# A change to a kernel

A Trainium2 kernel in raw Bass. Each change is traced through the code before it is run; then its result is given, and at the end why.

## The inputs

From the reference program:

~~~python
D_MODEL = 2048
BATCH = 1
SEQ = 256
DEPTH = 1
CHUNK = 64
WINDOW = 128
WINDOW_CHUNKS = WINDOW // CHUNK
ATTN_WIDTH = D_MODEL // 2
ATTN_HEAD_DIM = 64
ATTN_HEADS = ATTN_WIDTH // ATTN_HEAD_DIM
ATTN_KV_HEADS = max(1, ATTN_HEADS // 8)
ATTN_KV_WIDTH = ATTN_KV_HEADS * ATTN_HEAD_DIM
RET_WIDTH = D_MODEL - ATTN_WIDTH
RET_HEADS = 4
RET_HEAD_DIM = RET_WIDTH // RET_HEADS
D_MIX = ATTN_WIDTH + RET_WIDTH
D_FF = ((8 * D_MODEL // 3 + 255) // 256) * 256
ROPE_BASE = 10000.0
EPS = 1e-6
IN_SPLITS = (ATTN_WIDTH, ATTN_KV_WIDTH, ATTN_KV_WIDTH, RET_WIDTH, RET_WIDTH, RET_WIDTH, RET_WIDTH)
D_IN = sum(IN_SPLITS)
kernel_name = 'hybrid_swa_sink_retention_macaron'
_drawn_inputs = setup_inputs
def setup_inputs(seed: int = 0) -> dict:
    key = jax.random.key(seed)
    ks = jax.random.split(key, 16)
    def normal(k, shape, scale):
        return jax.random.normal(k, shape, jnp.float32) * scale
    return {
        'x': normal(ks[0], (BATCH, SEQ, D_MODEL), 1.0),
        'norm_ffn1_w': 1.0 + normal(ks[1], (DEPTH, D_MODEL), 0.02),
        'ffn1_w_gate': normal(ks[2], (DEPTH, D_MODEL, D_FF), D_MODEL ** -0.5),
        'ffn1_w_up': normal(ks[3], (DEPTH, D_MODEL, D_FF), D_MODEL ** -0.5),
        'ffn1_w_down': normal(ks[4], (DEPTH, D_FF, D_MODEL), D_FF ** -0.5),
        'norm_mix_w': 1.0 + normal(ks[5], (DEPTH, D_MODEL), 0.02),
        'w_in': normal(ks[6], (DEPTH, D_MODEL, D_IN), D_MODEL ** -0.5),
        'attn_sinks': normal(ks[7], (DEPTH, ATTN_HEADS), 1.0),
        'ret_gn_w': 1.0 + normal(ks[8], (DEPTH, RET_WIDTH), 0.02),
        'w_out': normal(ks[9], (DEPTH, D_MIX, D_MODEL), D_MIX ** -0.5),
        'norm_ffn2_w': 1.0 + normal(ks[10], (DEPTH, D_MODEL), 0.02),
        'ffn2_w_gate': normal(ks[11], (DEPTH, D_MODEL, D_FF), D_MODEL ** -0.5),
        'ffn2_w_up': normal(ks[12], (DEPTH, D_MODEL, D_FF), D_MODEL ** -0.5),
        'ffn2_w_down': normal(ks[13], (DEPTH, D_FF, D_MODEL), D_FF ** -0.5),
        'norm_final_w': 1.0 + normal(ks[14], (D_MODEL,), 0.02),
    }
def setup_inputs(seed=0):
    import zlib
    import numpy as np
    out = dict(_drawn_inputs(seed))
    spreads = {}
    factors = {'norm_ffn1_w': 5.322,
     'norm_mix_w': 3.399,
     'attn_sinks': 171.817,
     'ret_gn_w': 64.432,
     'norm_ffn2_w': 32.869,
     'norm_final_w': 21.64}
    for name, (base, spread) in spreads.items():
        noise = np.random.default_rng([zlib.crc32(name.encode()), seed]).standard_normal(out[name].shape)
        drawn = base * np.exp(spread * noise) if base else spread * noise
        out[name] = __import__('jax').numpy.asarray(drawn.astype(out[name].dtype))
    for name, factor in factors.items():
        out[name] = (out[name] * factor).astype(out[name].dtype)
    return out
~~~

## The kernel

This version passes the check below. Parts that the changes do not touch are left out, as marked.

~~~python
from contextlib import ExitStack
import numpy as np
import concourse.bass as bass
from concourse import mybir
P = 128
D = 2048
SEQ = 256
T = SEQ // P
KT = D // P
F = 5632
W = 512
NF = F // W
ND = D // W
D_IN = 5376
NI = 1 + D_IN // W
W_LAST = D_IN % W
CH = 64
HD = 64
KV = 2
QUAD = 4
NQ = 16 // QUAD
RH = 4
RD = 256
A_K, A_V, A_Q, R_Q, R_V, R_G = 0, 128, 256, 1280, 3328, 4352
EPS = 1e-6
RAW = 4
LEAD = 4
HALF = 2 * W
G_FFN = [0, 3 * NF + NI + 4]
G_IN = 3 * NF
G_OUT = G_IN + NI
HALVES = 8 * (G_FFN[1] + 3 * NF)
X_FFN = [2, 2 + 4 * NF + 8]
X_OUT = 2 + 4 * NF
FFN1, MIX, FFN2, FINAL = range(4)
PAIRS = KT // 2
HEAD_TURN = {5: (0, 3), 12: (3, 7), 13: (7, 11), 14: (11, 14), 15: (14, 16)}
LATE = 2
SQ = 32
TURNED = 8
FIRST_X = {20: (0, 3), 21: (3, 6), 22: (6, 9), 24: (9, 12), 25: (12, 15), 26: (15, 16)}
LAST_H = {16: (0, 5), 17: (5, 8), 18: (8, 12)}
EARLY = 4
SINGLE = 2 * EARLY
ALONE = 4
XT_PIECES = [(0, 1), (1, 2), (2, 4), (4, 6), (6, 8), (8, 10), (10, 12), (12, 16)]
XT_ON_ACT = 3
GATE_PIECES = [(0, 1), (1, 2), (2, 3), (3, 4), (4, 6), (6, 8), (8, 10), (10, 12), (12, 16)]
def piece_of(pieces, kt):
    return next(i for i, (a, b) in enumerate(pieces) if a <= kt < b)
def ends_slot(i):
    return GATE_PIECES[i][1] % 4 == 0
ALU = mybir.AluOpType
ACT = mybir.ActivationFunctionType
AX = mybir.AxisListType
# ... lines 56 to 58 left out
def build(nc, x_d, xT_d, g1, u1, d1, w_in, sinks_d, gn_d, w_out, g2, u2, d2, fw_d, ident_d, cos_d, sin_d,
          decay_d, out_d):
    ffn_w = [(g1, u1, d1), (g2, u2, d2)]
    with ExitStack() as ctx:
        def sb(name, shape, dt=F32, stack=ctx):
            return stack.enter_context(nc.sbuf_tensor(name, shape, dt))
        def sem(name):
            return ctx.enter_context(nc.semaphore(name))
# ... lines 67 to 71 left out
        sq = sb("sq", [P, 4, T, ND])
        ms = sb("ms", [P, 4, T])
        ms_eps = sb("ms_eps", [P, 4, T])
        rstd = sb("rstd", [P, 4, T])
        minus_half = sb("minus_half", [P, T])
        lmax = sb("lmax", [P, T * QUAD])
        neg_m = sb("neg_m", [P, T * QUAD])
        sink_m = sb("sink_m", [P, T * QUAD])
        sink_e = sb("sink_e", [P, T * QUAD])
        den = sb("den", [P, T * QUAD])
        den2 = sb("den2", [P, T * QUAD])
        rden = sb("rden", [P, T * QUAD])
        stats = sb("stats", [P, RH, T, 6])
        mv = sb("mv", [P, RH, T, 2])
        var_eps = sb("var_eps", [P, RH, T])
        gn_rstd = sb("gn_rstd", [P, RH, T])
        warm = sb("warm", [P, 2])
        sb("to_line", [P, 24])
        x = sb("x", [P, T, D])
        xT_hi = sb("xT_hi", [P, KT, SEQ], F32R)
        xT_lo = sb("xT_lo", [P, KT, SEQ], F32R)
        raw = sb("raw", [P, RAW, 4 * W])
        w_hi = sb("w_hi", [P, LEAD, 2, W], F32R)
        w_lo = sb("w_lo", [P, LEAD, 2, W], F32R)
        proj = sb("proj", [P, T, D_IN])
        cos = sb("cos", [P, T, RD // 2])
        sin = sb("sin", [P, T, RD // 2])
        junk = sb("junk", [P, T, W], BF16)
        decay = sb("decay", [P, RH, 3 * P])
        with ExitStack() as ffn:
            hT_hi = sb("hT_hi", [P, 4, SEQ], F32R, ffn)
            hT_lo = sb("hT_lo", [P, 4, SEQ], F32R, ffn)
            sg = sb("sg", [P, T, W], F32, ffn)
# ... lines 105 to 117 left out
        last_hT_hi, last_hT_lo = attT_hi[:, 0:4, :], attT_lo[:, 0:4, :]
# ... lines 119 to 132 left out
        ps = ctx.enter_context(nc.psum_tensor("ps", [P, 8, W], F32))
        B_GATE, B_UP, B_DOWN = 0, 2, 4
# ... lines 135 to 149 left out
        lo_ready = sem("lo_ready")
# ... lines 151 to 155 left out
        sq_ready = sem("sq_ready")
        ms_added = sem("ms_added")
        ms_ready = sem("ms_ready")
# ... lines 159 to 206 left out
        last_done = sem("last_done")
        x_final = sem("x_final")
        x_weighted = sem("x_weighted")
# ... lines 210 to 214 left out
        def place(t, hh):
            return (hh % 2) * QUAD + t * 2 + hh // 2
        def x_bank(norm, p):
            return (0, 1, 2, 3, 4, 5, 2, 3)[p]
        def f32(ap):
            return ap.bitcast(F32)
        def head_cols(hd):
            return proj[:, :, R_Q + 2 * RD * hd:R_Q + 2 * RD * (hd + 1)]
        def turned_head(hd):
            return head_cols(hd - 1) if hd else proj[:, :, 0:2 * RD]
        def rot_view(half, head):
            qk = proj[:, :, R_Q:R_V].rearrange("p t (h q d) -> p t q h d", q=2, h=RH)
            return qk[:, :, :, head, half * (RD // 2):(half + 1) * (RD // 2)]
        @block.sync
        def _(sp):
            def load(g, s, src, width=W):
                if not (isinstance(g, int) and g == 0):
                    sp.wait_ge(lo_ready, 8 * g + 2 * s - 6)
                dst = raw[:, s, :].rearrange("p (k c) -> p k c", k=4)[:, :, 0:width]
                sp.dma_start(dst, src).then_inc(raw_loaded[s], 16)
            def rows(w, r0, c0, width=W):
                return w[bass.ds(r0, 4 * P), bass.ds(c0, width)].rearrange("(k p) c -> p k c", p=P)
            def load_x(n):
                cols = slice(n * W, (n + 1) * W)
                sp.dma_start(x[:, :, cols], x_d.rearrange("(t p) c -> p t c", p=P)[:, :, cols]
                             ).then_inc(x_loaded[n], 16)
            def load_ffn_in(f, g, i, loaded=0):
                for part in range(2):
                    for s in range(4):
                        if 4 * part + s >= loaded:
                            load(g + part, s, rows(ffn_w[f][part], 4 * P * s, i * W))
                        if loaded and part == 1:
                            for n in {0: (0, 1), 1: (2,), 2: (3,)}.get(s, ()):
                                load_x(n)
            def load_ffn_down(f, g, i):
                for s in range(4):
                    load(g, s, rows(ffn_w[f][2], i * W, s * W))
# ... lines 252 to 266 left out
            def load_gate(i):
                kt0, kt1 = GATE_PIECES[i]
                s = kt0 // 4
                sp.dma_start(raw[:, s, (kt0 - 4 * s) * W:(kt1 - 4 * s) * W].rearrange("p (k c) -> p k c", k=kt1 - kt0),
                             g1[kt0 * P:kt1 * P, 0:W].rearrange("(k p) c -> p k c", p=P)
                             ).then_inc(raw_loaded[s] if ends_slot(i) else gate_piece_loaded[i], 16)
# ... lines 273 to 296 left out
            for n in range(ND - 1):
                sp.wait_ge(dve_out_ready, n + 1)
                sp.dma_start(ov[:, 1, n * W:(n + 1) * W], normed[:, 1, n * W:(n + 1) * W]).then_inc(stored, 16)
            sp.wait_ge(stored, 16 * T * ND)
        @block.tensor
        def _(pe):
            def half(g, k, a_hi, a_lo, kt, bank, first, last, width=W):
                pe.wait_ge(lo_ready, 8 * g + (k + 1))
                for j in range(2):
                    for t in range(T):
                        out = ps[:, bank + t, 0:width]
                        xh, xl = (a[:, kt + j, t * P:(t + 1) * P] for a in (a_hi, a_lo))
                        wh, wl = (w[:, k % LEAD, j, 0:width] for w in (w_hi, w_lo))
                        pe.matmul(out, xh, wh, start=first and j == 0, stop=False)
                        pe.matmul(out, xh, wl, start=False, stop=False)
                        mm = pe.matmul(out, xl, wh, start=False, stop=last and j == 1)
                mm.then_inc(half_used, 1)
            def early_half(k):
                outs = [ps[:, B_GATE + t, :] for t in range(T)]
                for j in range(2):
# ... lines 317 to 322 left out
                    for t in range(T):
                        pe.matmul(outs[t], xT_hi[:, kt, t * P:(t + 1) * P], w_hi[:, k % LEAD, j, :],
                                  start=kt == 0, stop=False)
                    pe.wait_ge((even_lo_ready, lo_ready)[j], k + 1)
                    for t in range(T):
                        pe.matmul(outs[t], xT_hi[:, kt, t * P:(t + 1) * P], w_lo[:, k % LEAD, j, :],
                                  start=False, stop=False)
                    pe.wait_ge((even_xT_lo_ready, xT_lo_ready)[j], k + 1)
                    for t in range(T):
                        mm = pe.matmul(outs[t], xT_lo[:, kt, t * P:(t + 1) * P], w_hi[:, k % LEAD, j, :],
                                       start=False, stop=False)
                mm.then_inc(half_used, 1)
            def turn(bank, col, src):
                return pe.transpose(ps[0:src.shape[1], bank, col:col + P], src, ident[:])
            def turn_x(norm, p):
# ... lines 338 to 350 left out
                for j in range(2):
                    for t in range(T):
                        kt = 2 * p + j
                        mm = turn(bank, j * SEQ + t * P, x[:, t, kt * P:(kt + 1) * P])
                mm.then_inc(xT_turned, 1)
            def wide(norm, g, bank):
                for k in range(8):
                    if norm == FFN1 and bank == B_GATE and k < EARLY:
                        early_half(k)
                        continue
                    if norm is not None and bank == B_GATE:
                        pe.wait_ge(xT_lo_ready, PAIRS * norm + k + 1)
                    half(g, k, xT_hi, xT_lo, 2 * k, bank, k == 0, k == 7)
                    if norm == FFN2 and bank == B_GATE and 2 <= k < 6:
                        turn_x(norm, k + 2)
            def down(f, g, i):
                pe.wait_ge(hT_lo_ready, 2 * (NF * f + i) + 2)
                for n in range(ND):
                    if n > 0:
                        pe.wait_ge(x_added, 4 * i + (X_FFN[f] + n - 1))
                    for u in range(2):
                        half(g, 2 * n + u, hT_hi, hT_lo, 2 * u, B_DOWN + 2 * (n % 2), u == 0, u == 1)
            def last_down(f, g):
# ... lines 374 to 377 left out
                    for u in range(2):
                        if n == 0:
                            pe.wait_ge(hT_lo_ready, 2 * (NF * f + i) + u + 1)
                        half(g, 2 * n + u, last_hT_hi, last_hT_lo, 2 * u, bank, u == 0, u == 1)
                    if f == 0 and n in (1, 2):
                        turn_x(MIX, 2 * n - 2)
                        turn_x(MIX, 2 * n - 1)
                if f == 0:
                    for p in (4, 5):
                        turn_x(MIX, p)
                    return
                for t in range(T):
                    for n in range(ND - LATE, ND):
                        if t == 0:
                            pe.wait_ge(x_added, 4 * i + (X_FFN[f] + n - 1))
                        for kt in range(4):
                            if t == 0 and kt % 2 == 0:
                                pe.wait_ge(lo_ready, 8 * g + 2 * n + kt // 2 + 1)
                            out = ps[:, B_DOWN + 2 * (n % 2) + t, :]
                            wh, wl = (w[:, (2 * n + kt // 2) % LEAD, kt % 2, :] for w in (w_hi, w_lo))
                            xh, xl = (a[:, kt, t * P:(t + 1) * P] for a in (last_hT_hi, last_hT_lo))
                            pe.matmul(out, xh, wh, start=kt == 0, stop=False)
                            pe.matmul(out, xh, wl, start=False, stop=False)
                            mm = pe.matmul(out, xl, wh, start=False, stop=kt == 3)
                        mm.then_inc(last_done, 1)
            def ffn(f):
                norm = (FFN1, FFN2)[f]
                wide(norm, G_FFN[f], B_GATE)
                wide(norm, G_FFN[f] + 1, B_UP)
                if f == 0:
                    pe.wait_ge(ident_loaded, 16)
                def step(i):
                    g = 3 * i + (G_FFN[f] - 1)
                    pe.wait_ge(silu_done, 2 * i + T * NF * f)
                    wide(None, g, B_GATE)
                    pe.wait_ge(h_ready, 2 * i + T * NF * f)
                    wide(None, g + 1, B_UP)
                    down(f, g + 2, i - 1)
                with pe.Fori(1, NF) as i:
                    step(i)
                last_down(f, G_FFN[f] + 3 * NF - 1)
            def logits(quad):
# ... lines 420 to 422 left out
                for t in range(T):
                    for pair in range(2):
                        for r in range(2):
                            for c in range(2):
                                n = CH if t == 0 and c == 0 else 2 * CH
                                c0 = (t * 2 + pair) * P
                                mm = pe.matmul(ps[c * CH:(c + 1) * CH, B_DOWN + 2 + r, c0:c0 + n],
                                               qT[r * HD:(r + 1) * HD, t, pair * P + c * CH:pair * P + (c + 1) * CH],
                                               kT[r * HD:(r + 1) * HD, t, c, 0:n], start=True, stop=True)
                mm.then_inc(logits_ready, 1)
            def weigh(quad):
                pe.wait_ge(probsT_ready, quad)
                pe.wait_ge(v_in_ready, quad)
                for t in range(T):
                    for c in range(2):
                        for r in range(2):
                            out = ps[r * HD:(r + 1) * HD, B_DOWN + 2, :].rearrange("p (k s) -> p k s", k=2)
                            heads = probsT_of[:, r * QUAD + t * 2:r * QUAD + t * 2 + 2, c * CH:(c + 1) * CH]
                            mm = pe.matmul(out[:, :, t * P + c * CH:t * P + (c + 1) * CH], v[:, t, c, :], heads,
                                           start=True, stop=True)
                mm.then_inc(pv_done, 1)
            def in_projection():
                def pair(i, quad=None):
                    for e in range(2):
                        pe.wait_ge(proj_ready, 2 * i + (e + 1))
                        for k in range(8):
# ... lines 449 to 456 left out
                            if quad is None and (e, k) == (1, 2):
                                pe.wait_ge(proj_ready, 2 + 1)
                                for g in range(KV):
                                    for t in range(T):
                                        mm = turn(B_DOWN, (g * T + t) * P,
                                                  proj[:, t, A_K + g * HD:A_K + (g + 1) * HD])
                                mm.then_inc(k_turned, 1)
                            if quad is not None and (e, k) == (0, 1):
                                pe.wait_ge(kT_ready, 6)
                                pe.wait_ge(q_in_ready, quad)
                                for t in range(T):
                                    for two in range(2):
                                        mm = turn(B_DOWN, (t * 2 + two) * P, q_in[:, t, two * P:(two + 1) * P])
                                mm.then_inc(q_turned, 1)
                            if quad is not None and (e, k) == (0, 3):
                                logits(quad)
# ... lines 473 to 480 left out
            def retention_start(hd):
                pe.wait_ge(rot, 6 * (hd + 1))
                pe.wait_ge(proj_ready, 2 + NI)
                for qk in range(2):
                    for dt in range(2):
                        for t in range(T):
                            c0 = qk * RD + dt * P
                            mm = turn(B_GATE + qk, dt * SEQ + t * P, head_cols(hd)[:, t, c0:c0 + P])
                mm.then_inc(rqk_turned, 1)
            def retention_scores(hd):
                if hd < RH - 1:
# ... lines 492 to 508 left out
            def retention_out(hd):
                pe.wait_ge(scores_ready, hd + 1)
                if hd:
                    pe.wait_ge(y_raw_ready, T * hd)
                for t in range(T):
                    for m in range(t + 1):
                        c0 = 2 * P * m + (t - m) * P
                        mm = pe.matmul(ps[:, B_UP + 1, t * RD:(t + 1) * RD], scores[:, c0:c0 + P],
                                       proj[:, m, R_V + hd * RD:R_V + (hd + 1) * RD], start=m == 0, stop=m == t)
                mm.then_inc(ret_done, 1)
            def retention_turn(hd):
                pe.wait_ge(y_ready, hd + 1)
                for k2 in range(2):
                    for t in range(T):
                        mm = turn(B_UP, k2 * SEQ + t * P, y[:, t, k2 * P:(k2 + 1) * P])
                mm.then_inc(y_turned, 1)
            def warm_up(products):
                for _ in range(products):
                    pe.matmul(ps[:, 0, :], junk[:, 0, 0:P], junk[:, 0, :], start=True, stop=True)
# ... lines 528 to 559 left out
        def _(act):
            def gate_wait(kt):
                i = piece_of(GATE_PIECES, kt)
                act.wait_ge(raw_loaded[kt // 4] if ends_slot(i) else gate_piece_loaded[i], 16)
            def split_single(kt):
                gate_wait(kt)
                act.activation(w_hi[:, kt // 2, kt % 2, :], raw[:, kt // 4, (kt % 4) * W:(kt % 4 + 1) * W],
                               ACT.Copy).then_inc((even_hi_ready, hi_ready)[kt % 2], 1)
            def xT_single(kt):
                act.wait_ge(xT_loaded[piece_of(XT_PIECES, kt)], 16)
                if kt == 1:
                    act.wait_ge(xT_loaded[0], 16)
                act.activation(xT_hi[:, kt, :], xT_raw[:, kt, :], ACT.Copy,
                               scale=norms_raw[:, kt:kt + 1]).then_inc((even_xT_hi_ready, xT_hi_ready)[kt % 2], 1)
# ... lines 574 to 586 left out
            def position(g, k, width=W):
                if not (isinstance(g, int) and 8 * g + k + LEAD >= HALVES):
                    split(g, k + LEAD, width)
            def xT(norm, p):
                if norm == FFN1:
                    act.wait_ge(xT_loaded[piece_of(XT_PIECES, 2 * p)], 16)
                elif norm == FFN2 and p < 2:
                    act.wait_ge(first_x_turned, 1)
                else:
                    act.wait_ge(xT_turned, p + 1 if norm == MIX else PAIRS + p - 1)
                for j in range(2):
                    kt = 2 * p + j
                    src = xT_raw[:, kt, :] if norm == FFN1 else ps[:, x_bank(norm, p), j * SEQ:(j + 1) * SEQ]
                    weight = norms_raw[:, kt:kt + 1] if norm == FFN1 else norms[:, norm, kt:kt + 1]
                    a = act.activation(xT_hi[:, kt, :], src, ACT.Copy, scale=weight)
                a.then_inc(xT_hi_ready, 1)
            def square(norm, n, t, count):
                if count > 1:
                    act.wait_ge(sq_ready, count - 1)
                act.activation(junk[:, count % 2, :], x[:, t, n * W:(n + 1) * W], ACT.Square,
                               accum_out=sq[:, norm, t, n:n + 1]).then_inc(sq_ready, 1)
            def squares(norm, n):
                if norm == FFN1:
                    act.wait_ge(x_loaded[n], 16)
                else:
                    act.wait_ge(x_added, {MIX: X_FFN[0] + 4 * (NF - 1), FFN2: X_OUT + 4,
                                          FINAL: X_FFN[1] + 4 * (NF - 1)}[norm] + n + 1)
                for t in range(T):
                    square(norm, n, t, T * (ND * norm + n) + t)
            def silu(f, g, i):
                act.wait_ge(half_used, 8 * g + 8)
                for t in range(T):
                    if not (isinstance(i, int) and f == 0):
                        act.wait_ge(h_ready, 2 * i + (T * NF * f + t - 1))
                    act.activation(sg[:, t, :], ps[:, B_GATE + t, :], ACT.Silu,
                                   scale=rstd[:, (FFN1, FFN2)[f], t:t + 1]).then_inc(silu_done, 1)
            def hT(f, i, dst=hT_hi, bank=B_DOWN):
                for b in range(2):
                    act.wait_ge(hT_turned, 2 * i + (T * NF * f + b + 1))
                    act.activation(dst[:, 2 * b:2 * b + 2, :].rearrange("p k s -> p (k s)"), ps[:, bank + b, :],
                                   ACT.Copy).then_inc(hT_hi_ready, 1)
            def ffn(f):
                g0 = G_FFN[f]
                norm = (FFN1, FFN2)[f]
                for k in range(16):
                    if 1 <= k < 5:
                        xT(norm, k + 3)
                    position(g0, k)
                    if f == 0 and 8 <= k < 12:
                        squares(norm, k - 8)
                    if f == 1 and 6 <= k < 8:
                        squares(norm, k - 4)
                    if k == (13 if f == 0 else 9):
                        act.wait_ge(rstd_ready, (FFN1, FFN2)[f] + 1)
                        silu(f, g0, 0)
                def step(i, last=False):
                    g = 3 * i + (g0 - 1)
                    for k in range(24):
                        if last and k == 21:
                            hT(f, i, last_hT_hi, B_GATE)
                        position(g, k)
                        if k == 7:
                            silu(f, g, i)
                        if k == TURNED + 1:
                            hT(f, i - 1)
                with act.Fori(1, NF - 1) as i:
                    step(i)
                step(NF - 1, last=True)
                g = g0 + 3 * NF - 1
                for k in range(8):
                    position(g, k)
                    if f == 0:
                        if k in (3, 5):
                            xT(MIX, k - 3)
                            xT(MIX, k - 2)
                            squares(MIX, (k - 3) // 2)
                        if k == 7:
                            for p in (4, 5):
                                xT(MIX, p)
                            squares(MIX, 2)
                    elif k in (2, 3):
                        squares(FINAL, k - 2)
            def proj_out(b, bank, width=W):
                act.wait_ge(half_used, 8 * b + (8 * G_IN + 8))
                for t in range(T):
                    a = act.activation(proj[:, t, bass.ds(b * W, width)], ps[:, bank + t, 0:width], ACT.Copy,
                                       scale=rstd[:, MIX, t:t + 1])
                a.then_inc(proj_ready, 1)
# ... lines 675 to 708 left out
            for n in range(XT_ON_ACT):
                kt0, kt1 = XT_PIECES[n]
                c0 = 3 * KT + kt0 * SEQ if n else 0
                act.dma_start(head[:, c0:3 * KT + kt1 * SEQ],
                              xT_d[:, c0:3 * KT + kt1 * SEQ]).then_inc(xT_loaded[n], 16)
            act.sem_inc(proj_ready, 2)
            act.wait_ge(zeros_ready, 1)
# ... lines 716 to 755 left out
                    a.then_inc(y_ready, 1)
                if q == 22:
                    squares(FFN2, 0)
                if q in (27, 29):
                    for p in range(2):
                        xT(FFN2, q - 27 + p)
                if q == 26:
                    squares(FFN2, 1)
            ffn(1)
            def scale_first(n):
                yb = normed[:, 0, n * W:(n + 1) * W]
                act.activation(yb, yb, ACT.Copy, scale=rstd[:, FINAL, 0:1]).then_inc(first_out_ready, 1)
            def late_square(t, i):
                act.wait_ge(x_final, LATE * t + i + 1)
                square(FINAL, ND - LATE + i, t, T * (ND * FINAL + ND - LATE) + LATE * t + i)
            for i in range(LATE):
                late_square(0, i)
            act.wait_ge(rstd_ready, FINAL + 1)
            act.wait_ge(x_weighted, T * (ND - LATE) + LATE)
            for n in range(ND):
                scale_first(n)
                if n % 2:
                    late_square(1, n // 2)
            act.wait_ge(rstd_ready, FINAL + T)
            act.wait_ge(x_weighted, T * ND)
            yb = normed[:, 1, (ND - 1) * W:D]
            act.activation(yb, yb, ACT.Copy, scale=rstd[:, FINAL, 1:2]).then_inc(act_out_ready, 1)
            act.wait_ge(act_out_ready, 1)
            act.dma_start(out_d.rearrange("(t p) c -> p t c", p=P)[:, 1, (ND - 1) * W:D], yb).then_inc(stored, 16)
        @block.vector
        def _(dve):
            def split(g, k, width=W):
                g, k = g + k // 8, k % 8
                dve.wait_ge(hi_ready, 8 * g + (k + 1))
                words = raw[:, k // 2, (k % 2) * HALF:(k % 2 + 1) * HALF].rearrange("p (k c) -> p k c", k=2)
                dve.tensor_tensor(w_lo[:, k % LEAD, :, 0:width], words[:, :, 0:width],
                                  f32(w_hi[:, k % LEAD, :, 0:width]), ALU.subtract).then_inc(lo_ready, 1)
            def position(g, k, width=W):
                if not (isinstance(g, int) and 8 * g + k + LEAD >= HALVES):
                    split(g, k + LEAD, width)
            def split_single(kt):
                dve.wait_ge((even_hi_ready, hi_ready)[kt % 2], kt // 2 + 1)
                dve.tensor_tensor(w_lo[:, kt // 2, kt % 2, :], raw[:, kt // 4, (kt % 4) * W:(kt % 4 + 1) * W],
                                  f32(w_hi[:, kt // 2, kt % 2, :]),
                                  ALU.subtract).then_inc((even_lo_ready, lo_ready)[kt % 2], 1)
            def first_xT_hi():
                dve.wait_ge(xT_loaded[0], 16)
                dve.tensor_scalar(xT_hi[:, 0, :], xT_raw[:, 0, :], norms_raw[:, 0:1], None,
                                  ALU.mult).then_inc(first_xT_hi_ready, 1)
            def xT_lo_single(kt):
                if kt == 0:
                    dve.wait_ge(first_xT_hi_ready, 1)
                else:
                    dve.wait_ge((even_xT_hi_ready, xT_hi_ready)[kt % 2], kt // 2 + kt % 2)
                dve.scalar_tensor_tensor(out=xT_lo[:, kt, :], in0=xT_raw[:, kt, :], scalar=norms_raw[:, kt:kt + 1],
                                         in1=f32(xT_hi[:, kt, :]), op0=ALU.mult, op1=ALU.subtract
                                         ).then_inc((even_xT_lo_ready, xT_lo_ready)[kt % 2], 1)
            def xT(norm, p):
                dve.wait_ge(xT_hi_ready, PAIRS * norm + p + 1)
                for j in range(2):
                    kt = 2 * p + j
                    src = xT_raw[:, kt, :] if norm == FFN1 else ps[:, x_bank(norm, p), j * SEQ:(j + 1) * SEQ]
                    weight = norms_raw[:, kt:kt + 1] if norm == FFN1 else norms[:, norm, kt:kt + 1]
                    a = dve.scalar_tensor_tensor(out=xT_lo[:, kt, :], in0=src,
                                                 scalar=weight, in1=f32(xT_hi[:, kt, :]),
                                                 op0=ALU.mult, op1=ALU.subtract)
                a.then_inc(xT_lo_ready, 1)
            def mean_square(norm, t0=0, t1=T):
                done = T * ND * norm + (T * ND if norm != FINAL else T * (ND - LATE) + LATE * t1)
                dve.wait_ge(sq_ready, done)
                dve.tensor_reduce(ms[:, norm, t0:t1], sq[:, norm, t0:t1, :], AX.X, ALU.add).then_inc(ms_added, 1)
                dve.wait_ge(ms_added, norm + t0 + 1)
                dve.tensor_scalar(ms_eps[:, norm, t0:t1], ms[:, norm, t0:t1], 1.0 / D, EPS, ALU.mult,
                                  ALU.add).then_inc(ms_ready, 1)
            def gated(f, g, i):
                dve.wait_ge(half_used, 8 * g + 16)
                for t in range(T):
                    dve.wait_ge(silu_done, 2 * i + (T * NF * f + t + 1))
                    if not (isinstance(i, int) and f == 0) and t == 0:
                        dve.wait_ge(hT_turned, 2 * i + T * NF * f)
                    dve.scalar_tensor_tensor(out=h[:, t, :], in0=ps[:, B_UP + t, :],
                                             scalar=rstd[:, (FFN1, FFN2)[f], t:t + 1], in1=sg[:, t, :],
                                             op0=ALU.mult, op1=ALU.mult).then_inc(h_ready, 1)
            def turn_piece(piece, bank):
                dst, src = piece // 4, piece % 4
                out = ps[dst * SQ:(dst + 1) * SQ, bank:bank + 2, :].rearrange(
                    "p b (j t c) -> p t (b j) c", j=2, t=T)[:, :, :, src * SQ:(src + 1) * SQ]
                blocks = h[src * SQ:(src + 1) * SQ, :, :].rearrange(
                    "p t (k c) -> p t k c", k=4)[:, :, :, dst * SQ:(dst + 1) * SQ]
                return dve.transpose(out, blocks)
            def turn_h(f, i, part):
                if part == 0:
                    dve.wait_ge(h_ready, 2 * i + (T * NF * f + 2))
                    dve.wait_ge(x_added, 4 * i + (X_FFN[f] - 1))
                for piece in (2 * part, 2 * part + 1):
                    m = turn_piece(piece, B_DOWN)
                if part == TURNED - 1:
                    m.then_inc(hT_turned, 2)
            def turn_last_h(f, p0, p1):
                if p0 == 0:
                    dve.wait_ge(h_ready, 2 * (NF - 1) + (T * NF * f + 2))
                for piece in range(p0, p1):
                    m = turn_piece(piece, B_GATE)
                if p1 == 16:
                    m.then_inc(hT_turned, 2)
            def hT_lo_of(f, i, b, hi=hT_hi, lo=hT_lo, bank=B_DOWN):
                dve.wait_ge(hT_hi_ready, 2 * i + (T * NF * f + b + 1))
                dve.tensor_tensor(lo[:, 2 * b:2 * b + 2, :].rearrange("p k s -> p (k s)"), ps[:, bank + b, :],
                                  f32(hi[:, 2 * b:2 * b + 2, :].rearrange("p k s -> p (k s)")),
                                  ALU.subtract).then_inc(hT_lo_ready, 1)
            def hT(f, i):
                for b in range(2):
                    hT_lo_of(f, i, b)
            def turn_first_x(p0, p1):
# ... lines 870 to 880 left out
                if p1 == 16:
                    m.then_inc(first_x_turned, 1)
            def add(g, k, n, scale):
                dve.wait_ge(half_used, 8 * g + (k + 1))
                for t in range(T):
                    xb = x[:, t, n * W:(n + 1) * W]
                    a = dve.scalar_tensor_tensor(out=xb, in0=ps[:, B_DOWN + 2 * (n % 2) + t, :], scalar=scale,
                                                 in1=xb, op0=ALU.mult, op1=ALU.add)
                a.then_inc(x_added, 1)
            def ffn(f):
                g0 = G_FFN[f]
                for k in range(16):
                    if 1 <= k < 5:
                        xT((FFN1, FFN2)[f], k + 3)
                    position(g0, k)
                    if k == (12 if f == 0 else 8):
                        mean_square((FFN1, FFN2)[f])
                    if k == 15:
                        dve.wait_ge(rstd_ready, (FFN1, FFN2)[f] + 1)
                        gated(f, g0, 0)
                def step(i, last=False):
                    g = 3 * i + (g0 - 1)
                    for k in range(24):
                        if last and k == 17:
                            add(g, k, 0, 0.5)
                        if last and k in LAST_H:
                            turn_last_h(f, *LAST_H[k])
                        if last and k == 19:
                            add(g, k, 1, 0.5)
                            turn_last_h(f, 12, 16)
                        if last and k == 21:
                            hT_lo_of(f, i, 0, last_hT_hi, last_hT_lo, B_GATE)
                            add(g, k, 2, 0.5)
                            hT_lo_of(f, i, 1, last_hT_hi, last_hT_lo, B_GATE)
                        position(g, k)
                        if k < TURNED:
                            turn_h(f, i - 1, k)
                        if k == TURNED + 1:
                            hT(f, i - 1)
                        if k == 15:
                            gated(f, g, i)
                        if k >= 16 and k % 2 and not (last and k in (17, 19, 21)):
                            add(g, k, (k - 16) // 2, 0.5)
                with dve.Fori(1, NF - 1) as i:
                    step(i)
                step(NF - 1, last=True)
                g = g0 + 3 * NF - 1
                if f == 1:
                    dve.wait_ge(fw_loaded, 16)
                for k in range(8 if f == 0 else 2 * (ND - LATE)):
                    late = k == (7 if f == 0 else 3)
                    if not late:
                        position(g, k)
                    if k % 2:
                        add(g, k, k // 2, 0.5)
                    if late and f == 1:
                        position(g, k)
                    if f == 1 and k % 2:
                        for t in range(T):
                            weigh_final(t, k // 2)
                    if f == 0 and k in (3, 5):
                        xT(MIX, k - 3)
                        xT(MIX, k - 2)
                    if f == 0 and k == 7:
                        xT(MIX, 4)
                        xT(MIX, 5)
                        position(g, k)
            def weigh_final(t, n):
                cols = slice(n * W, (n + 1) * W)
                if t == 0 and n < ND - LATE:
                    dve.wait_ge(x_added, X_FFN[1] + 4 * (NF - 1) + n + 1)
                dve.tensor_tensor(normed[:, t, cols], x[:, t, cols], final_w[:, cols],
                                  ALU.mult).then_inc(x_weighted, 1)
            def turn_probs(b0, b1):
                for b in range(b0, b1):
                    d, c = b // 4, b % 4
                    m = dve.transpose(probsT_of[d * SQ:(d + 1) * SQ, :, c * SQ:(c + 1) * SQ],
                                      probs_of[c * SQ:(c + 1) * SQ, :, d * SQ:(d + 1) * SQ])
                return m
            def turn_head(hd, p0, p1):
                if p0 == 0:
                    dve.wait_ge(rot, 6 * (hd + 1))
                for piece in range(p0, p1):
                    dst, src = piece // 4, piece % 4
                    out = turned_head(hd).rearrange("p t (u c) -> p t u c", c=P)
                    blocks = head_cols(hd).rearrange("p t (u c) -> p t u c", c=P)
                    m = dve.transpose(out[dst * SQ:(dst + 1) * SQ, :, :, src * SQ:(src + 1) * SQ],
                                      blocks[src * SQ:(src + 1) * SQ, :, :, dst * SQ:(dst + 1) * SQ])
                if p1 == 16:
                    m.then_inc(head_turned, 1)
            def in_pair(i, j=None):
                for k in range(16):
# ... lines 973 to 990 left out
                    if k == 3:
# ... lines 992 to 995 left out
                        dve.tensor_reduce(lmax[:], ps[:, B_DOWN + 2:B_DOWN + 4, :].rearrange(
                            "p t (h c) -> p (t h) c", h=QUAD), AX.X, ALU.max).then_inc(soft, 1)
                        dve.wait_ge(soft, 4 * j + 2)
                        dve.scalar_tensor_tensor(out=neg_m[:], in0=lmax[:], scalar=-HD ** -0.5,
# ... lines 1000 to 1002 left out
                        dve.tensor_tensor(sink_m[:], sinks[:, bass.ds(8 * j, 8)], neg_m[:],
                                          ALU.add).then_inc(sink_m_ready, 1)
                    if k == 6:
                        dve.wait_ge(sink_e_ready, j + 1)
                        dve.tensor_tensor(den2[:], den[:], sink_e[:], ALU.add).then_inc(soft, 1)
                        dve.wait_ge(soft, 4 * j + 3)
                        dve.reciprocal(rden[:], den2[:]).then_inc(soft, 1)
                        dve.wait_ge(probs_ready, j + 1)
                        dve.wait_ge(soft, 4 * j + 4)
                        dve.tensor_tensor(probs_of, probs_of, rden[:].unsqueeze(2).to_broadcast([P, T * QUAD, P]),
                                          ALU.mult).then_inc(probs_scaled, 1)
                    if k == 7:
                        dve.wait_ge(probs_scaled, j + 1)
# ... lines 1016 to 1021 left out
                    if k == 15:
                        dve.wait_ge(attT_hi_ready, j + 1)
                        dve.tensor_tensor(attT_lo[:, bass.ds(2 * j, 2), :],
                                          ps[:, B_DOWN + 2, :].rearrange("p (k s) -> p k s", k=2),
                                          f32(attT_hi[:, bass.ds(2 * j, 2), :]),
                                          ALU.subtract).then_inc(attT_lo_ready, 1)
            dve.memset(junk[:], 0.0).then_inc(zeros_ready, 1)
            dve.sem_inc(x_added, X_FFN[0])
            dve.sem_inc(attT_lo_ready, 1)
# ... lines 1031 to 1036 left out
            dve.wait_ge(mix_consts, 16 * 5)
            dve.tensor_scalar(neg_sinks[:], sinks[:], -1.0, None, ALU.mult).then_inc(neg_sinks_ready, 1)
            in_pair(0)
            dve.wait_ge(neg_sinks_ready, 1)
# ... lines 1041 to 1044 left out
            for q in range(32):
# ... lines 1046 to 1057 left out
                if q == 4 * (RH - 1):
                    dve.wait_ge(rqk_turned, 1)
                    dve.tensor_copy(rkT.rearrange("p k s -> p (k s)"), ps[:, B_GATE + 1, :]).then_inc(rkT_ready, 1)
                if q % 4 == 2 and q < 16:
                    hd = q // 4
                    dve.wait_ge(scores_done, hd + 1)
                    dve.tensor_tensor(scores, ps[:, B_UP, 0:3 * P], decay[:, hd, :], ALU.mult).then_inc(scores_ready, 1)
                if q % 4 == 3 and q < 16:
                    hd = q // 4
# ... lines 1067 to 1075 left out
                        dve.wait_ge(y_ready, hd)
                    for t in range(T):
                        dve.scalar_tensor_tensor(out=y_raw[:, t, :], in0=ps[:, B_UP + 1, t * RD:(t + 1) * RD],
                                                 scalar=mv[:, hd, t, 0:1],
                                                 in1=proj[:, t, R_G + hd * RD:R_G + (hd + 1) * RD],
                                                 op0=ALU.subtract, op1=ALU.mult).then_inc(y_raw_ready, 1)
                if q in FIRST_X:
                    turn_first_x(*FIRST_X[q])
                if q in (27, 29):
                    for p in range(2):
                        xT(FFN2, q - 27 + p)
            ffn(1)
            for t in range(T):
                for i in range(LATE):
                    n = ND - LATE + i
                    dve.wait_ge(last_done, LATE * t + i + 1)
                    xb = x[:, t, n * W:(n + 1) * W]
                    dve.scalar_tensor_tensor(out=xb, in0=ps[:, B_DOWN + 2 * (n % 2) + t, :], scalar=0.5, in1=xb,
                                             op0=ALU.mult, op1=ALU.add).then_inc(x_final, 1)
                    dve.wait_ge(x_final, LATE * t + i + 1)
                    weigh_final(t, n)
                mean_square(FINAL, t, t + 1)
            dve.wait_ge(rstd_ready, FINAL + T)
            dve.wait_ge(x_weighted, T * ND)
            for n in range(ND - 1):
                yb = normed[:, 1, n * W:(n + 1) * W]
                dve.tensor_scalar(yb, yb, rstd[:, FINAL, 1:2], None, ALU.mult).then_inc(dve_out_ready, 1)
        @block.gpsimd
        def _(pool):
            def rsqrt_of_norm(norm, t0=0, t1=T):
                pool.wait_ge(ms_ready, norm + t0 + 1)
                pool.tensor_tensor(rstd[:, norm, t0:t1], ms_eps[:, norm, t0:t1], minus_half[:, t0:t1],
                                   ALU.pow).then_inc(rstd_ready, 1)
            def stage(j):
                again = j > 0
                if again:
                    pool.wait_ge(proj_ready, j + (2 + 1))
                    pool.wait_ge(q_turned, j)
                    pool.wait_ge(v_in_ready, j)
# ... lines 1115 to 1127 left out
            def rotate(hd):
# ... lines 1129 to 1131 left out
                if hd:
                    pool.wait_ge(rot, step)
                pool.tensor_tensor(rot_a, t1, s, ALU.mult).then_inc(rot, 1)
                pool.tensor_tensor(rot_b, t2, s, ALU.mult).then_inc(rot, 1)
                pool.wait_ge(rot, step + 2)
                pool.tensor_tensor(t1, t1, c, ALU.mult).then_inc(rot, 1)
                pool.tensor_tensor(t2, t2, c, ALU.mult).then_inc(rot, 1)
                pool.wait_ge(rot, step + 4)
                pool.tensor_tensor(t1, t1, rot_b, ALU.subtract).then_inc(rot, 1)
                pool.tensor_tensor(t2, t2, rot_a, ALU.add).then_inc(rot, 1)
            def rsqrt_of_head(hd):
                pool.wait_ge(mv_ready, T * (hd + 1))
                pool.tensor_scalar(var_eps[:, hd, :], mv[:, hd, :, 1], EPS, None, ALU.add).then_inc(var_eps_ready, 1)
                pool.wait_ge(var_eps_ready, hd + 1)
                pool.tensor_tensor(gn_rstd[:, hd, :], var_eps[:, hd, :], minus_half[:], ALU.pow).then_inc(gn_ready, 1)
# ... lines 1147 to 1169 left out
            for hd in range(RH):
                pool.wait_ge(proj_ready, 2 + 4 + hd if hd < RH - 1 else 2 + NI)
                rotate(hd)
                if hd < 2:
# ... lines 1174 to 1179 left out
def constants():
    inv = np.float32(10000.0) ** (-np.arange(0, RD, 2, dtype=np.float32) / np.float32(RD))
    ang = np.arange(SEQ, dtype=np.float32)[:, None] * inv.astype(np.float32)[None, :]
    by_token = [f(ang).astype(np.float32).reshape(T, P, RD // 2).transpose(1, 0, 2) for f in (np.cos, np.sin)]
    log_gamma = np.log(1.0 - 2.0 ** (-5.0 - np.arange(RH, dtype=np.float64)))
    n = np.arange(SEQ)
    dist = n[None, :] - n[:, None]
    full = np.where(dist >= 0, np.exp(log_gamma[:, None, None] * np.maximum(dist, 0)), 0.0) * RD ** -0.5
    tiles = np.concatenate([full[:, 0:P, :], full[:, P:SEQ, P:SEQ]], axis=2)
    return {"ident": np.eye(P, dtype=np.float32), "cos": by_token[0], "sin": by_token[1],
            "decay": tiles.transpose(1, 0, 2).astype(np.float32)}
def kernel(**inputs):
# ... lines 1192 to 1194 left out
    def by_feature(w, n):
        return w.reshape(n, P).T
# ... lines 1197 to 1215 left out
    for name, arr in arrays.items():
        arr = np.ascontiguousarray(arr)
        feed[f"in_{name}"] = arr
        args.append(nc.dram_tensor(f"in_{name}", arr.shape, mybir.dt.from_np(arr.dtype), kind="ExternalInput").ap())
    out = nc.dram_tensor("out", (SEQ, D), F32, kind="ExternalOutput").ap()
# ... lines 1221 to 1224 left out
~~~

## The check

Each version is built for the chip and then run in the instruction-level simulator with its race detector on. The run must end, and the outputs must be finite and agree with the reference within bounds. A version can fail by a data race, a semaphore race, a deadlock, NaN or inf, wrong values, a read of memory that it has not written, or a refusal by the build. The simulator fills memory that was never written with NaN and refuses most reads of bytes that still belong to an earlier tile. The race detector takes semaphore waits and drains, with what follows from them, as order. Queue order serves between TensorE's matmuls and transposes, except in the row-tile case below; on another engine it does not order a compute instruction's write after an earlier compute instruction's read, whatever the distance. It also counts as data races, when nothing orders them, two engines on one PSUM bank and 32-partition quadrant, reads included; two matmuls from different row tiles of one tiling mode into one bank and quadrant; and two Pool instructions in which different Q7 cores both read or both write the same 16 partitions, the cores being counted from each operand's start partition. A wait on an engine's compute instruction covers its earlier compute instructions. Most reads of SBUF or PSUM bytes last written under another tensor's name are refused, padding included.

## Change 1, to the kernel above

~~~diff
--- before.py
+++ after.py
@@ -36,6 +36,7 @@
 PAIRS = KT // 2
 HEAD_TURN = {5: (0, 3), 12: (3, 7), 13: (7, 11), 14: (11, 14), 15: (14, 16)}
 LATE = 2
+LAST_W = W // 2
 SQ = 32
 TURNED = 8
 FIRST_X = {20: (0, 3), 21: (3, 6), 22: (6, 9), 24: (9, 12), 25: (12, 15), 26: (15, 16)}
@@ -86,6 +87,7 @@
         var_eps = sb("var_eps", [P, RH, T])
         gn_rstd = sb("gn_rstd", [P, RH, T])
         warm = sb("warm", [P, 2])
+        sq_last, ms_part = warm[:, 0:1], warm[:, 1:2]
         sb("to_line", [P, 24])
         x = sb("x", [P, T, D])
         xT_hi = sb("xT_hi", [P, KT, SEQ], F32R)
@@ -390,16 +392,19 @@
                     for n in range(ND - LATE, ND):
                         if t == 0:
                             pe.wait_ge(x_added, 4 * i + (X_FFN[f] + n - 1))
-                        for kt in range(4):
-                            if t == 0 and kt % 2 == 0:
-                                pe.wait_ge(lo_ready, 8 * g + 2 * n + kt // 2 + 1)
-                            out = ps[:, B_DOWN + 2 * (n % 2) + t, :]
-                            wh, wl = (w[:, (2 * n + kt // 2) % LEAD, kt % 2, :] for w in (w_hi, w_lo))
-                            xh, xl = (a[:, kt, t * P:(t + 1) * P] for a in (last_hT_hi, last_hT_lo))
-                            pe.matmul(out, xh, wh, start=kt == 0, stop=False)
-                            pe.matmul(out, xh, wl, start=False, stop=False)
-                            mm = pe.matmul(out, xl, wh, start=False, stop=kt == 3)
-                        mm.then_inc(last_done, 1)
+                        width = LAST_W if (t, n) == (T - 1, ND - 1) else W
+                        for c0 in range(0, W, width):
+                            for kt in range(4):
+                                if t == 0 and kt % 2 == 0:
+                                    pe.wait_ge(lo_ready, 8 * g + 2 * n + kt // 2 + 1)
+                                cols = slice(c0, c0 + width)
+                                out = ps[:, B_DOWN + 2 * (n % 2) + t, cols]
+                                wh, wl = (w[:, (2 * n + kt // 2) % LEAD, kt % 2, cols] for w in (w_hi, w_lo))
+                                xh, xl = (a[:, kt, t * P:(t + 1) * P] for a in (last_hT_hi, last_hT_lo))
+                                pe.matmul(out, xh, wh, start=kt == 0, stop=False)
+                                pe.matmul(out, xh, wl, start=False, stop=False)
+                                mm = pe.matmul(out, xl, wh, start=False, stop=kt == 3)
+                            mm.then_inc(last_done, 1)
             def ffn(f):
                 norm = (FFN1, FFN2)[f]
                 wide(norm, G_FFN[f], B_GATE)
@@ -768,16 +773,25 @@
             def late_square(t, i):
                 act.wait_ge(x_final, LATE * t + i + 1)
                 square(FINAL, ND - LATE + i, t, T * (ND * FINAL + ND - LATE) + LATE * t + i)
+            def last_squares():
+                count = T * ND * (FINAL + 1) - 1
+                for part, accum in ((0, sq[:, FINAL, T - 1, ND - 1:ND]), (1, sq_last)):
+                    act.wait_ge(x_final, T * LATE + part)
+                    act.wait_ge(sq_ready, count + part - 1)
+                    c0 = (ND - 1) * W + part * LAST_W
+                    act.activation(junk[:, (count + part) % 2, 0:LAST_W], x[:, T - 1, c0:c0 + LAST_W], ACT.Square,
+                                   accum_out=accum).then_inc(sq_ready, 1)
             for i in range(LATE):
                 late_square(0, i)
             act.wait_ge(rstd_ready, FINAL + 1)
             act.wait_ge(x_weighted, T * (ND - LATE) + LATE)
             for n in range(ND):
                 scale_first(n)
-                if n % 2:
-                    late_square(1, n // 2)
+                if n == 1:
+                    late_square(1, 0)
+            last_squares()
             act.wait_ge(rstd_ready, FINAL + T)
-            act.wait_ge(x_weighted, T * ND)
+            act.wait_ge(x_weighted, T * ND + 1)
             yb = normed[:, 1, (ND - 1) * W:D]
             act.activation(yb, yb, ACT.Copy, scale=rstd[:, FINAL, 1:2]).then_inc(act_out_ready, 1)
             act.wait_ge(act_out_ready, 1)
@@ -827,6 +841,16 @@
                 dve.wait_ge(ms_added, norm + t0 + 1)
                 dve.tensor_scalar(ms_eps[:, norm, t0:t1], ms[:, norm, t0:t1], 1.0 / D, EPS, ALU.mult,
                                   ALU.add).then_inc(ms_ready, 1)
+            def last_mean_square():
+                all_but_last = T * ND * (FINAL + 1)
+                dve.wait_ge(sq_ready, all_but_last)
+                dve.tensor_reduce(ms[:, FINAL, 1:2], sq[:, FINAL, 1:2, :], AX.X, ALU.add).then_inc(ms_added, 1)
+                dve.wait_ge(ms_added, FINAL + T)
+                dve.tensor_scalar(ms_part, ms[:, FINAL, 1:2], 1.0 / D, EPS, ALU.mult, ALU.add).then_inc(ms_added, 1)
+                dve.wait_ge(ms_added, FINAL + T + 1)
+                dve.wait_ge(sq_ready, all_but_last + 1)
+                dve.scalar_tensor_tensor(out=ms_eps[:, FINAL, 1:2], in0=sq_last, scalar=1.0 / D, in1=ms_part,
+                                         op0=ALU.mult, op1=ALU.add).then_inc(ms_ready, 1)
             def gated(f, g, i):
                 dve.wait_ge(half_used, 8 * g + 16)
                 for t in range(T):
@@ -945,8 +969,8 @@
                         xT(MIX, 4)
                         xT(MIX, 5)
                         position(g, k)
-            def weigh_final(t, n):
-                cols = slice(n * W, (n + 1) * W)
+            def weigh_final(t, n, c0=0, width=W):
+                cols = slice(n * W + c0, n * W + c0 + width)
                 if t == 0 and n < ND - LATE:
                     dve.wait_ge(x_added, X_FFN[1] + 4 * (NF - 1) + n + 1)
                 dve.tensor_tensor(normed[:, t, cols], x[:, t, cols], final_w[:, cols],
@@ -1088,15 +1112,21 @@
             for t in range(T):
                 for i in range(LATE):
                     n = ND - LATE + i
-                    dve.wait_ge(last_done, LATE * t + i + 1)
-                    xb = x[:, t, n * W:(n + 1) * W]
-                    dve.scalar_tensor_tensor(out=xb, in0=ps[:, B_DOWN + 2 * (n % 2) + t, :], scalar=0.5, in1=xb,
-                                             op0=ALU.mult, op1=ALU.add).then_inc(x_final, 1)
-                    dve.wait_ge(x_final, LATE * t + i + 1)
-                    weigh_final(t, n)
-                mean_square(FINAL, t, t + 1)
+                    width = LAST_W if (t, n) == (T - 1, ND - 1) else W
+                    for part in range(W // width):
+                        dve.wait_ge(last_done, LATE * t + i + part + 1)
+                        c0 = part * width
+                        xb = x[:, t, n * W + c0:n * W + c0 + width]
+                        dve.scalar_tensor_tensor(out=xb, in0=ps[:, B_DOWN + 2 * (n % 2) + t, c0:c0 + width], scalar=0.5,
+                                                 in1=xb, op0=ALU.mult, op1=ALU.add).then_inc(x_final, 1)
+                        dve.wait_ge(x_final, LATE * t + i + part + 1)
+                        weigh_final(t, n, c0, width)
+                if t == 0:
+                    mean_square(FINAL, 0, 1)
+                else:
+                    last_mean_square()
             dve.wait_ge(rstd_ready, FINAL + T)
-            dve.wait_ge(x_weighted, T * ND)
+            dve.wait_ge(x_weighted, T * ND + 1)
             for n in range(ND - 1):
                 yb = normed[:, 1, n * W:(n + 1) * W]
                 dve.tensor_scalar(yb, yb, rstd[:, FINAL, 1:2], None, ALU.mult).then_inc(dve_out_ready, 1)
~~~

### Trace

1. The diff, hunk by hunk.
- Constants: `LAST_W = W // 2` = 256.
- SBUF: `sq_last` and `ms_part` become columns 0 and 1 of `warm`.
- PE `last_down`: for (t, n) = (1, 3), the output in `ps` bank 7 is produced in two column halves, each ending in `last_done`.
- ACT: `last_squares` replaces `late_square(1, 1)`. It touches `junk`, `x`, `sq`, `sq_last`, `sq_ready` and `x_final`. The `x_weighted` wait rises by one.
- DVE: `last_mean_square` is added (`ms`, `ms_part`, `ms_eps`, `ms_added`, `ms_ready`).
- DVE: `weigh_final` takes a column offset and a width.
- DVE tail: (1, 3) is added and weighted in two parts, then `last_mean_square` runs. The `x_weighted` wait rises to 9.

2. Counting `last_done`. The PE order is (0,2) gives 1, (0,3) gives 2, (1,2) gives 3, (1,3) columns 0:256 gives 4, and (1,3) columns 256:512 gives 5. DVE waits `LATE * t + i + part + 1`: 1, 2, 3, then 2+1+0+1 = 4, then 5. Each wait names the group whose bytes it reads, so the numbers close.

3. Do the two halves damage each other's accumulation? For c0 = 256 and kt = 0 the matmul has `start=True` in bank 7. By the Trainium skill's PSUM page, `first_mm` clears the written bits of the whole 2 KiB bank over the touched quadrants, but not the data. The group at columns 0:256 has already issued all its matmuls on the in-order TensorE, and no later matmul adds to it. Its sums remain, so the values survive.

4. Are the operands of the halves right? `cols` indexes `w_hi` and `w_lo` inside a 512-wide slot, and the output has the same 256 columns. The weight slots for n = 3 are (6 + kt // 2) % 4, that is 2 and 3, and they are not refilled at the end of the kernel. The `lo_ready` waits remain at t == 0, where `range(0, W, 512)` has one trip, so the t = 0 path is as before. This closes.

5. What does DVE do with bank 7 once `last_done` is 4? The bank is `B_DOWN + 2 * (n % 2) + t` = 4 + 2 + 1 = 7. On part 0, DVE executes `dve.wait_ge(last_done, LATE * t + i + part + 1)` with value 4, then reads `ps[:, B_DOWN + 2 * (n % 2) + t, c0:c0 + width]`, that is bank 7, columns 0:256, all 128 partitions.

6. What does PE do at that time? After `mm.then_inc(last_done, 1)` for c0 = 0, the `for c0` loop goes straight to c0 = 256. That trip has four kt values with three matmuls each, so twelve matmuls write bank 7, columns 256:512, all four quadrants. The only waits in this body are `x_added` and `lo_ready`, both guarded by `t == 0`, and here t = 1. PE therefore waits for nothing from DVE.

7. Could any other edge order them? DVE's part 0 read follows increment 4. The matmuls that bring `last_done` to 5 come after that increment in PE order, and DVE waits for 5 only in part 1, after the part 0 read. PE has no wait after value 4, so neither "read before the second half" nor "second half before read" is established. The columns are disjoint but the bank and quadrants are the same. The Trainium skill's PSUM page describes a TensorE write and a VectorE read on one bank and quadrant as a collision even at disjoint columns, and the check counts it as a data race. The old code had one group per bank with a single increment at its end, so DVE touched bank 7 only after PE had finished with it. The suspicion becomes a finding.

8. Earlier reads in the same tail use other banks. (0,2) is bank 4, (0,3) is bank 6 and (1,2) is bank 5. PE's later writes go to 6, 5 and 7, so the reads behind values 1, 2 and 3 never share a bank with a pending write. The collision is confined to bank 7.

9. ACT square counts. `late_square(0, 0)` and `(0, 1)` have counts 28 and 29, and `late_square(1, 0)` has 2 * 14 + 2 = 30, leaving `sq_ready` at 31. In `last_squares`, count = 31. Part 0 waits `x_final` 4 and `sq_ready` 30, writes `junk` slot 1 (last used by count 29, whose completion makes 30) and raises the total to 32. Part 1 waits `x_final` 5 and `sq_ready` 31, writes `junk` slot 0 (last used by count 30, completion 31) and raises it to 33. Both slot reuses are covered.

10. DVE mean square. `all_but_last` = 2 * 4 * 4 = 32, which covers part 0 and every earlier square. `ms_added` is 4 after the t = 0 call. The reduce makes 5, matching `FINAL + T`; the `ms_part` write makes 6, matching `FINAL + T + 1`. The last instruction waits `sq_ready` 33 before reading `sq_last`, and one increment takes `ms_ready` to 5, the value Pool awaits for t0 = 1. Algebraically, (sum of sq)/D + EPS + sq_last/D equals the old `ms_eps`.

11. `warm` as storage. Its other uses lie in left-out lines and are not guessed at. Within the tail, ACT's accumulator writes column 0 before DVE reads it, by the wait for 33, and DVE writes column 1 before reading it, by the wait for 6. Both are under the one tensor name.

12. `x_weighted`. There are 4 increments from n = 0 and 1, 2 from t = 0, then 1 + 2 from t = 1: 9 in total. Both final waits are `T * ND + 1` = 9. ACT's earlier wait for 6 needs the four early ones and both t = 0 ones. No wait is unreachable: ACT needs `x_final` 4 and 5, which depend only on PE and DVE progress.

13. Can ACT's square read `x` while DVE writes it? Part 0 squares columns 1536:1792 while DVE adds into 1792:2048, which are disjoint SBUF bytes. `weigh_final` only reads `x`. This closes.

14. Weighing. Counts, values and buffer reuse close, and no deadlock appears. The fault is the split of one PSUM bank between a TensorE writer and a VectorE reader: DVE's add on bank 7, columns 0:256, against the twelve matmuls into bank 7, columns 256:512. No semaphore chain separates them on any schedule, so the race detector should report it. Data values would likely be right in the simulator, so the race is the first fault expected.

Verdict before the run: it fails with a data race (chance of passing: 4 in 100).

### Result

The version failed with a data race.

~~~text
PsumBankConflict: PSUM bank conflict (core 0): DVE READ(ps) and the earlier PE WRITE(ps) both use PSUM bank 7, partitions 0-31, and nothing orders them: the earlier instruction is PE instruction #8020 and engine DVE is only synchronized with PE instructions through #8008.
Prior Instruction I-3118 :  PE Matmult out=[dt.float32@ps_set+3840:[[4096, 128], [1, 256]]] in=[dt.float32r@w_hi_set+3840:[[4096, 128], [1, 256]], dt.float32r@attT_lo_set+896:[[2048, 128], [1, 128]]] start_tensor_calc=False stop_tensor_calc=True tile_size=(128, 128) tile_position=(0, 0)  update:S[last_done]++1
Current Instruction I-5665 : DVE TensorScalarPtr wait:S[last_done]>=4 out=[dt.float32@x_set+3584:[[4096, 128], [1, 256]]] in=[dt.float32@ps_set+3584:[[4096, 128], [1, 256]], 0.5, dt.float32@x_set+3584:[[4096, 128], [1, 256]]] op0=AluOpType.mult reverse0=False op1=AluOpType.add reverse1=False apply_transpose=False is_tensor_scalar_addr=False is_scalar_tensor_tensor=True is_tensor_tensor_scan=False negate_second_output=False  update:S[x_final]++1
~~~

## Trying a fix

Step 7 found this fault. PE #8020, I-3118, ends the twelve matmuls of `ps` columns 256:512 (offset 3840) in bank 7; DVE I-5665 reads columns 0:256 (offset 3584) behind `last_done` >= 4, hence PE only through #8008. The second half needs another bank, free by then.

~~~diff
--- before.py
+++ after.py
@@ -399,5 +399,6 @@
                                     pe.wait_ge(lo_ready, 8 * g + 2 * n + kt // 2 + 1)
                                 cols = slice(c0, c0 + width)
-                                out = ps[:, B_DOWN + 2 * (n % 2) + t, cols]
+                                bank = B_UP if c0 else B_DOWN + 2 * (n % 2) + t
+                                out = ps[:, bank, cols]
                                 wh, wl = (w[:, (2 * n + kt // 2) % LEAD, kt % 2, cols] for w in (w_hi, w_lo))
                                 xh, xl = (a[:, kt, t * P:(t + 1) * P] for a in (last_hT_hi, last_hT_lo))
@@ -1118,5 +1119,6 @@
                         c0 = part * width
                         xb = x[:, t, n * W + c0:n * W + c0 + width]
-                        dve.scalar_tensor_tensor(out=xb, in0=ps[:, B_DOWN + 2 * (n % 2) + t, c0:c0 + width], scalar=0.5,
+                        bank = B_UP if c0 else B_DOWN + 2 * (n % 2) + t
+                        dve.scalar_tensor_tensor(out=xb, in0=ps[:, bank, c0:c0 + width], scalar=0.5,
                                                  in1=xb, op0=ALU.mult, op1=ALU.add).then_inc(x_final, 1)
                         dve.wait_ge(x_final, LATE * t + i + part + 1)
~~~

The second half moves to bank 2 in writer and reader, while bank 7 gets no write after `last_done` 4. DVE last reads bank 2 in `gated`, before the `hT_lo_ready` increments that `last_down` awaits at n = 0, so the new write is ordered. Only `c0` = 256 changes bank, and every count stays. The remaining risk is a use of `warm` or of bank 2 in left-out lines, likely harmless. Chance of passing: 90 in 100.

The patched version passed the check.

The run confirms that no second fault hid behind the bank conflict in the simulator; the patched version was not run on a chip. The patch cures the fault and keeps both halves and their overlap, at the price of using bank 2 in the tail. The cause's "needs another bank" is too narrow: a PE wait for DVE's first read would also give order. What the forecast says of `warm` and bank 2 in left-out lines is a guess.

## Why change 1 failed

The deciding rule is that two engines may not use one bank and 32-partition quadrant unordered, even at disjoint columns. It stands in the check and in the Trainium skill's PSUM page. Before the change, a single `last_done` increment after the whole group of (1, 3) protected DVE's read. By that page a chip would be harmed when the accesses overlap: `PSUM_COLLISION`, status 1004, and mostly wrong data for the reader (not run).

The trace in hindsight. One reason is false: step 12 says that `x_final` 4 and 5 depend only on PE and DVE progress, but DVE's t = 0 `mean_square` first waits for `sq_ready` 30, which needs ACT's `late_square(0, 0)` and `late_square(0, 1)`. Those wait only for `x_final` 1 and 2 among DVE's tail increments, so step 12's conclusion stands. Steps 5 to 7 decided the case and hold.

Recounted and holding: `last_done` 1 to 5; `sq_ready` 31, 32, 33; `ms_added` 5 and 6; `ms_ready` 5; `x_weighted` 4 + 2 + 3 = 9; banks 4, 6, 5, 7.

Step 10's starting value of 4 for `ms_added` rests on a `mean_square` call for MIX that is left out (the one for FFN2 is printed in DVE's `ffn`), and step 9 likewise on unseen squares for MIX. Step 11 leaves the other uses of `warm` open. The patched version keeps all of these and passes, which settles them for the simulator. Step 14's guess about the simulated values of the failing version was not tested, since the run ended at the race.

To carry over. When a matmul group is split so that another engine may start on the first part, check that the parts lie in different PSUM banks (or quadrants), or that a wait separates the read from the later matmuls; disjoint columns are not enough.
